# A change to a kernel

A Trainium2 kernel in raw Bass. Each change is traced through the code before it is run; then its result is given, and at the end why.

## The inputs

From the reference program:

~~~python
D_MODEL = 1024
BATCH = 1
SEQ = 512
DEPTH = 2
CTX_LEN = 256
GRID_W = 64
HEAD_DIM = 64
N_HEADS_A = (D_MODEL // 2) // HEAD_DIM
N_KV_A = N_HEADS_A // 4
GQA_GROUP = N_HEADS_A // N_KV_A
WINDOW = 128
BLOCK = 128
BAND = BLOCK + 2 * WINDOW
CONV_CH = D_MODEL // 4
CONV_W = 3
DIFF_DIM = 32
N_HEADS_C = (D_MODEL // 4) // (2 * DIFF_DIM)
N_EXPERTS = 16
EXPERT_FF = D_MODEL
CAPACITY_FACTOR = 2
ROPE_THETA = 10000.0
EPS = 1e-6
NEG_INF = -1e30
A_Q = N_HEADS_A * HEAD_DIM
A_KV = N_KV_A * HEAD_DIM
C_QK = N_HEADS_C * 2 * DIFF_DIM
C_V = N_HEADS_C * 2 * DIFF_DIM
PROJ_SPLITS = (A_Q, A_KV, A_KV, CONV_CH, CONV_CH, CONV_CH, C_QK, C_QK, C_V)
PROJ_DIM = A_Q + 2 * A_KV + 3 * CONV_CH + 2 * C_QK + C_V
MIX_DIM = A_Q + CONV_CH + C_V
kernel_name = 'hybrid_parallel_heads_ec_moe_dit'
_drawn_inputs = setup_inputs
def setup_inputs(seed: int = 0) -> dict:
    key = jax.random.key(seed)
    ks = jax.random.split(key, 20)
    D = D_MODEL
    f32 = jnp.float32
    def nrm(k, shape, s):
        return jax.random.normal(k, shape, f32) * s
    return {
        'x': nrm(ks[0], (BATCH, SEQ, D), 1.0),
        'c': nrm(ks[1], (BATCH, D), 1.0),
        'ctx': nrm(ks[2], (BATCH, CTX_LEN, D), 1.0),
        'c_ctx': nrm(ks[3], (D,), 1.0),
        'w_ada': nrm(ks[4], (DEPTH, D, 6 * D), 0.5 * D ** -0.5),
        'b_ada': nrm(ks[5], (DEPTH, 6 * D), 0.02),
        'norm1': 1.0 + nrm(ks[6], (DEPTH, D), 0.02),
        'norm2': 1.0 + nrm(ks[7], (DEPTH, D), 0.02),
        'w_in': nrm(ks[8], (DEPTH, D, PROJ_DIM), D ** -0.5),
        'w_out': nrm(ks[9], (DEPTH, MIX_DIM, D), MIX_DIM ** -0.5),
        'attn_sink': nrm(ks[10], (DEPTH, N_HEADS_A), 0.5),
        'conv_w': nrm(ks[11], (DEPTH, CONV_W, CONV_CH), CONV_W ** -0.5),
        'diff_lambda': nrm(ks[12], (DEPTH, 4, DIFF_DIM), 0.1),
        'diff_subln': 1.0 + nrm(ks[13], (DEPTH, 2 * DIFF_DIM), 0.02),
        'router': nrm(ks[14], (DEPTH, D, N_EXPERTS), D ** -0.5),
        'w_gate': nrm(ks[15], (DEPTH, N_EXPERTS, D, EXPERT_FF), D ** -0.5),
        'w_up': nrm(ks[16], (DEPTH, N_EXPERTS, D, EXPERT_FF), D ** -0.5),
        'w_down': nrm(ks[17], (DEPTH, N_EXPERTS, EXPERT_FF, D), EXPERT_FF ** -0.5),
        'norm_final': 1.0 + nrm(ks[18], (D,), 0.02),
    }
def setup_inputs(seed=0):
    import zlib
    import numpy as np
    out = dict(_drawn_inputs(seed))
    spreads = {}
    factors = {'norm1': 5.367,
     'norm2': 6.235,
     'attn_sink': 8.0,
     'diff_subln': 190.915,
     'norm_final': 23.819,
     'diff_lambda': 2.739}
    for name, (base, spread) in spreads.items():
        noise = np.random.default_rng([zlib.crc32(name.encode()), seed]).standard_normal(out[name].shape)
        drawn = base * np.exp(spread * noise) if base else spread * noise
        out[name] = __import__('jax').numpy.asarray(drawn.astype(out[name].dtype))
    for name, factor in factors.items():
        out[name] = (out[name] * factor).astype(out[name].dtype)
    return out
~~~

## The kernel

This version passes the check below. Parts that the changes do not touch are left out, as marked.

~~~python
import math
from contextlib import ExitStack
import numpy as np
import concourse.bass as bass
from concourse import mybir
F32 = mybir.dt.float32
F32R = mybir.dt.float32r
BF16 = mybir.dt.bfloat16
U32 = mybir.dt.uint32
ALU = mybir.AluOpType
ACT = mybir.ActivationFunctionType
AX_X = mybir.AxisListType.X
P = 128
# ... lines 14 to 19 left out
HEAD = 64
DIFF = 32
CAPACITY_FACTOR = 2
CONV_W = 3
SMALL_LOADS = 10
def rope_tables(seq):
# ... lines 26 to 37 left out
    tab = np.concatenate(parts, 1)
    return np.ascontiguousarray(tab.reshape(seq // P, P, -1).transpose(1, 0, 2))
def by_partition(w, rows, cols=None):
# ... lines 41 to 46 left out
def build_program(nc, x, c, ctx, c_ctx, w_ada, b_ada, norm1, norm2, w_in, w_out, attn_sink, conv_w,
                  diff_lambda, diff_subln, router, w_gate, w_up, w_down, norm_final, rope, out):
    DEPTH, D = norm1.shape
    PROJ = 256 * w_in.shape[1]
    SEQ, CTX = x.shape[1], ctx.shape[1]
    NX, NC = SEQ // P, CTX // P
    NB = NX + NC
    T = NB * P
    KD = D // P
    NE = router.shape[2]
    F = w_gate.shape[5]
    KF = F // P
    CAPX, CAPC = CAPACITY_FACTOR * SEQ // NE, CAPACITY_FACTOR * CTX // NE
    CAP = CAPX + CAPC
# ... lines 61 to 69 left out
    def sb(name, shape, dt=F32):
        return es.enter_context(nc.sbuf_tensor(name, shape, dt))
    def sem(name):
        return es.enter_context(nc.semaphore(name))
# ... lines 74 to 78 left out
    BIG = 7680
# ... lines 80 to 107 left out
    n_x = [area(BIG + 8448 + D * n, D) for n in range(3)]
    n_n = [area(BIG + 8448 + 3072 + D * n, D) for n in range(2)]
    n_j = area(BIG + 8448 + 5120, D)
    o_x = [area(BIG + D * n, D) for n in range(3)]
    o_n = [area(BIG + 3072 + D * n, D) for n in range(2)]
    o_h = [area(BIG + 5120 + D * n, 8, P) for n in range(2)]
    g1row = [area(BIG + 7168, D), area(BIG + 8192, D)]
    o_t = area(BIG + 9216, D)
    xg = area(BIG + 10240, D)
    sg = area(BIG + 12032, F)
    hrow = area(BIG + 13056, F)
    yg = area(BIG + 14080, D)
    work = area(BIG + 16128, SEQ)
    g2row = area(BIG + 16640, D)
    sqd = kd
    xs = [area(BIG + 5120 + 8 * CAP * n, 8, CAP) for n in range(2)]
    hTs = area(BIG + 5120 + 16 * CAP, 6, P)
    ident = sb("ident", [P, P])
    identb = sb("identb", [P, P], BF16)
# ... lines 127 to 133 stand in the diff
    pack = sb("pack", [P, 62])
    bcol = sb("bcol", [P, DEPTH, 48])
    cs = sb("cs", [P, KD, 32])
    modrow = sb("modrow", [P, 512])
    modsum = sb("modsum", [P, 4, 2])
    mod = sb("mod", [P, DEPTH, 48, 2])
    acol = sb("acol", [P, DEPTH, 2, KD, 2])
    sinkb = sb("sinkb", [P, DEPTH, HW])
    lamr = arena[:, 2 * P:2 * P + DEPTH * 4 * DIFF]
    lamp = sb("lamp", [P, DEPTH, 2, DIFF])
    lam2 = sb("lam2", [P, DEPTH, 2])
    nlam = sb("nlam", [P, DEPTH])
    sublc = sb("sublc", [P, DEPTH])
    stat = sb("stat", [P, 3, NB])
    smx = sb("smx", [P, 3, 8])
# ... lines 149 to 160 stand in the diff
    gcur = sb("gcur", [P, 2])
    gidx = sb("gidx", [CAP, 1], U32)
    sidx = sb("sidx", [P, 2], U32)
    perch = sb("perch", [1, 5, 2])
    psum = es.enter_context(nc.psum_tensor("psum", [P, 4096], F32))
    def bank(b, n=512, off=0):
        return psum[:, b * 512 + off:b * 512 + off + n]
# ... lines 168 to 195 left out
    free = sem("ring_free")
    landed = [sem(f"ring_landed{s}") for s in range(RING)]
    def slot(n, k):
        return ring[:, n % RING, :].rearrange("p (k m) -> p k m", k=k)
    def arrive(e, n):
        e.wait_ge(landed[n % RING], 16 * (n // RING + 1))
# ... lines 202 to 222 left out
    def dlink(e, ins):
        chains["d"] += 1
        ins.then_inc(dch, 1)
        e.wait_ge(dch, chains["d"])
    def alink(e, ins):
        chains["a"] += 1
        ins.then_inc(ach, 1)
        e.wait_ge(ach, chains["a"])
    def plink(e, ins):
        chains["p"] += 1
        ins.then_inc(pch, 1)
        e.wait_ge(pch, chains["p"])
    def nq(l):
        return NB if l < DEPTH - 1 else NX
# ... lines 237 to 285 left out
    def signals(l):
        n = nq(l)
        s = dict.fromkeys("xn rt nt hd ha kvc ta ke vdc tb kde".split(), NB)
        s |= dict.fromkeys("pa pb".split(), NB - 1)
        s |= dict.fromkeys("rope ropeb".split(), NX)
        s |= dict.fromkeys("qe qde x1 ort orc oxn ot od oa lg".split(), n)
        s |= dict.fromkeys("S nm exp".split(), 16 * n)
        s |= dict.fromkeys("rc scaled T c4".split(), 8 * n)
        s |= dict.fromkeys("rl first".split(), 4 * n)
        s |= dict.fromkeys("AV mix".split(), 6 * n)
        s |= dict(dnorm=2 * n)
        s |= dict(cm=6 if l < DEPTH - 1 else 3, cx=3, ce=conv_results(l, 99))
# ... lines 298 to 304 stand in the diff
        s |= {f"{name}{j}": 16 * len(range(j, n, 3)) for j in range(3) for name in ("ox", "stx")}
        s |= {f"stn{j}": 16 * len(range(j, n, 2)) for j in range(2)}
        return s
    SIGNALS = [signals(l) for l in range(DEPTH)]
    stage_sem = {name: sem(name) for name in SIGNALS[0]}
    class Layer:
        def __init__(self, l):
            self.base = {name: sum(SIGNALS[j][name] for j in range(l)) for name in stage_sem}
        def __getitem__(self, name):
            return stage_sem[name]
        def __call__(self, name, value):
            return stage_sem[name], value + self.base[name]
    LS = [Layer(l) for l in range(DEPTH)]
    def mixc(k):
        return convo[:, k - 4, :] if k in (4, 5) else hT[:, k, :]
    def toks(b):
        return slice(b * P, (b + 1) * P)
    def stream(b):
        return 0 if b < NX else 1
# ... lines 324 to 338 left out
    def done_o(l, t):
        return LS[l]("po", t + 1) if t < nq(l) - 1 else (free, where[("wout", l)] + 4)
# ... lines 341 to 358 left out
    def _(sp):
        def load(n):
            if n >= RING:
                sp.wait_ge(free, n - RING + 1)
            src, k = units[n]
            sp.dma_start(slot(n, k), src).then_inc(landed[n % RING], 16)
        n = 0
        sp.wait_ge(s_cload, 16 * SMALL_LOADS)
        for l in range(DEPTH):
            base = where[("exp", l)]
            while n < base:
# ... lines 370 to 372 left out
                if n == where[("wout", 0)]:
                    for m, (src, k) in enumerate(ada_stream):
                        if m < ADA_SLOTS:
                            sp.wait_ge(free, ADA_SLOT + m + 1)
                        else:
                            sp.wait_ge(ada_free, m - ADA_SLOTS + 1)
                        sp.dma_start(slot(ADA_SLOT + m % ADA_SLOTS, k), src).then_inc(ada_landed[m % ADA_SLOTS], 16)
# ... lines 380 to 383 left out
            def load_matrix(which, expert, e, m0):
                for q in range(4):
                    m = base + m0 + q
                    sp.wait_ge(free, unit_no(l, e, m0 + q) + (1 - RING))
                    src = wv[which][expert, q] if isinstance(expert, int) else wv[which][bass.ds(expert, 1), q]
                    sp.dma_start(slot(m, 2), src).then_inc(landed[m % RING], 16)
# ... lines 390 to 398 left out
            n = base + UNITS_E * NE
    @block.gpsimd
    def _(pool):
        pool.memset(ident[:], 0.0)
        pool.memset(identb[:], 0.0)
        pool.memset(masks[:], 0.0)
        pool.memset(sel[:], 0.0)
# ... lines 406 to 414 stand in the diff
                               pattern=[[-1, P]], channel_multiplier=1)
        pool.affine_select(out=masks[:, 0, :], in_=masks[:, 0, :], compare_op=ALU.is_ge, fill=MASKED, base=0,
                           pattern=[[1, P]], channel_multiplier=-1)
        pool.affine_select(out=masks[:, 1, :], in_=masks[:, 1, :], compare_op=ALU.is_ge, fill=MASKED, base=0,
# ... lines 419 to 425 stand in the diff
            def rows(b):
                if l == 0:
                    return x[0, toks(b), :] if b < NX else ctx[0, (b - NX) * P:(b - NX + 1) * P, :]
                return res[toks(b), :]
            if l:
                pool.wait_ge(*LS[l - 1]("sc", 16 * NE))
                pool.wait_ge(*LS[l - 1]("sk", 16 * NE))
            pool.dma_start(ropet, rope).then_inc(L["tab"], 16)
            for t in range(NB):
                if t >= 3:
                    pool.wait_ge(*L("xn", t - 2))
                pool.dma_start(n_x[t % 3], rows(t)).then_inc(L[f"nx{t % 3}"], 16)
            for st in ATT[l]:
                if st.kind == "D":
# ... lines 440 to 442 left out
                    pool.tensor_scalar(p0, p0, smx[:, 2, u % 8:u % 8 + 1], None, ALU.mult).then_inc(L["first"], 1)
            tq = nq(l) * P
            pool.wait_ge(*L("mix", 2 * nq(l)))
            pool.tensor_tensor(sqd[:, :, 0:tq], dout[:, :, 0:tq], dout[:, :, 0:tq], ALU.mult).then_inc(L["dsq"], 1)
            pool.wait_ge(*L("AV", 6 * nq(l)))
            for t in range(3):
                pool.dma_start(o_x[t % 3], rows(t)).then_inc(L[f"ox{t % 3}"], 16)
            for t in range(nq(l)):
                pool.wait_ge(*L("x1", t + 1))
                pool.dma_start(res[toks(t), :], o_x[t % 3]).then_inc(L[f"stx{t % 3}"], 16)
                pool.wait_ge(*L("oxn", t + 1))
                pool.dma_start(xnd[toks(t), :], o_n[t % 2]).then_inc(L[f"stn{t % 2}"], 16)
                if t + 3 < nq(l):
                    pool.wait_ge(*L(f"stx{t % 3}", 16 * (t // 3 + 1)))
                    pool.dma_start(o_x[t % 3], rows(t + 3)).then_inc(L[f"ox{t % 3}"], 16)
            for j in range(3):
                pool.wait_ge(*L(f"stx{j}", 16 * len(range(j, nq(l), 3))))
            for j in range(2):
                pool.wait_ge(*L(f"stn{j}", 16 * len(range(j, nq(l), 2))))
            n_tok = CAP if l < DEPTH - 1 else CAPX
            pool.wait_ge(*L("ri", 1))
# ... lines 464 to 490 left out
            with pool.Fori(0, NE - 2) as e:
                pool.wait_ge(*L("gat", e * 16 + 32))
                pool.wait_ge(*L("xt", e + 2))
                pool.tensor_copy(gidx[0:n_tok, :], iT[0:n_tok, bass.ds(e + 2, 1)]).then_inc(L["gi"], 1)
# ... lines 495 to 498 left out
                pool.tensor_copy(sidx[:, 0:1], jT[:, 0, bass.ds(e, 1)]).then_inc(L["gi"], 1)
                if both:
                    pool.tensor_copy(sidx[:, 1:2], jT[:, 1, bass.ds(e, 1)]).then_inc(L["gi"], 1)
# ... lines 502 to 520 left out
        pool.dma_start(g1row[0], norm_final.rearrange("(a n) -> a n", a=1).broadcast_to([P, D])).then_inc(s_nf, 16)
        for t in range(3):
            pool.dma_start(o_x[t], res[toks(t), :]).then_inc(f_in[t % 3], 16)
        for t in range(NX):
            pool.wait_ge(f_out, t + 1)
            pool.dma_start(out[0, toks(t), :], o_x[t % 3]).then_inc(s_end, 16)
            if t + 3 < NX:
                pool.wait_ge(s_end, 16 * (t + 1))
                pool.dma_start(o_x[t % 3], res[toks(t + 3), :]).then_inc(f_in[t % 3], 16)
        pool.wait_ge(s_end, 16 * NX)
    @block.scalar
    def _(act):
# ... lines 533 to 545 left out
        for l in range(DEPTH):
            act.dma_start(rout[:, l], router[l].rearrange("(k p) e -> p k e", p=P)).then_inc(s_rout, 16)
# ... lines 548 to 554 left out
        for l in range(DEPTH):
# ... lines 556 to 563 left out
            for i in range(NB + 2):
                if i < NB:
# ... lines 566 to 568 left out
                    for k in range(4, 8):
                        ins = act.activation(hT[:, k, toks(t)], bank(1, P, (k - 4) * P), ACT.Identity,
                                             bias=mod[:, l, k, s:s + 1], scale=acol[:, l, 0, k, s:s + 1])
# ... lines 572 to 574 left out
                if 1 <= i <= NB:
# ... lines 576 to 590 left out
                    act.activation(v_sb[:, t, :], bank(kb, P, P), ACT.Copy).then_inc(L["kvc"], 1)
                if i >= 2:
                    t = i - 2
                    if t < nq(l):
                        act.wait_ge(*L("ta", t + 1))
                        act.activation(qT[:, :, toks(t)], bank(6).rearrange("p (a m) -> p a m", a=4), ACT.Copy,
                                       scale=HEAD ** -0.5).then_inc(L["qe"], 1)
            for i in range(NB + 1):
# ... lines 599 to 608 left out
                if i >= 1 and i - 1 < nq(l):
                    t = i - 1
                    act.wait_ge(*L("tb", t + 1))
                    act.activation(qdT[:, :, toks(t)], bank(6, 256).rearrange("p (a m) -> p a m", a=2), ACT.Copy,
                                   scale=DIFF ** -0.5).then_inc(L["qde"], 1)
            act.wait_ge(*L("ropeb", NX))
            act.wait_ge(*L("tb", NB))
            steps = ATT[l]
            def exponent(st, x):
# ... lines 618 to 622 left out
                act.activation(prob[u % NPROB][:, 0:st.width], psum[:, s0:s0 + st.width], ACT.Exp,
                               bias=smx[:, 0, u % 8:u % 8 + 1], accum_out=smx[:, 1, u % 8:u % 8 + 1]
                               ).then_inc(L["exp"], 1)
            for i in range(len(steps) + 2):
                j, part = conv_piece(l, i - 1)
                if part in ("high", "ctx") and j < 2:
                    act.wait_ge(*conv_done(l, j, part))
                    at, n = (1, SEQ) if part == "high" else (PADX + 1, CTX)
                    act.activation(upad[:, j, at:at + n], bank(6, n), ACT.Copy).then_inc(L["ce"], 1)
# ... lines 632 to 634 left out
                if i >= 2:
# ... lines 636 to 638 left out
                        act.wait_ge(*L("AV", reader_before(l, st.i)))
                    for x, buf in enumerate(st.pt):
                        at, n = turned_at(st, x), len(st.blocks)
                        ins = act.activation(PT[buf][:, 0:n, :],
                                             psum[:, at:at + n * P].rearrange("p (a m) -> p a m", a=n), ACT.Copy)
                    ins.then_inc(L["c4"], 1)
                    if i >= 4 and sums_here(l, steps[i - 4]):
# ... lines 646 to 676 stand in the diff
                act.activation(sg[:, 0:n_col], psum[:, 1024:1024 + n_col], ACT.Silu).then_inc(L["silu"], 1)
            for e, _ in body_experts(act):
                silu(e, unit_no(l, e, UP) if isinstance(e, int) and e == 0
                     else unit_no(l, e, GATE + 4 - UNITS_E))
            silu(NE - 1, unit_no(l, NE - 1, GATE + 4 - UNITS_E))
        for t in range(NX):
            act.wait_ge(f_in[t % 3], 16 * (t // 3 + 1))
            alink(act, act.activation(o_n[t % 2], o_x[t % 3], ACT.Square, accum_out=stat[:, 0, t:t + 1]))
            act.activation(stat[:, 1, t:t + 1], stat[:, 0, t:t + 1], ACT.Sqrt, bias=eps[:], scale=1.0 / D
                           ).then_inc(f_rms, 1)
    @block.tensor
    def _(pe):
        mm, tr = pe.matmul, pe.transpose
        pe.wait_ge(s_const, 1)
        pe.wait_ge(s_cload, 16 * SMALL_LOADS)
        tr(bank(0, 62), packr, ident[0:62, 0:62])
        tr(bank(1, 96), packb, ident[0:96, 0:96]).then_inc(s_pack, 1)
        pe.wait_ge(s_cs, 1)
        def ada_mm(gi, at=0):
# ... lines 696 to 698 left out
            for h in range(2):
# ... lines 700 to 709 left out
                ins.then_inc(free if gi < 4 else ada_free, 1)
# ... lines 711 to 720 left out
        for l in range(DEPTH):
            L = LS[l]
            last = l == DEPTH - 1
            for i in range(NB + 2):
# ... lines 725 to 735 left out
                if 1 <= i <= NB:
# ... lines 737 to 739 left out
                    if t >= 2:
                        pe.wait_ge(*L("kvc", t - 1))
                        pe.wait_ge(*L("rope", min(t - 1, NX)))
                    for j in range(3):
# ... lines 744 to 751 left out
                        if t == (NX if last and j < 2 else NB) - 1:
                            ins.then_inc(free, 1)
                        elif j == 2:
                            ins.then_inc(L["pa"], 1)
                if i >= 2:
# ... lines 757 to 768 left out
                    tr(bank(7, P, P), rk[t % 2][:, P:2 * P], ident[:]).then_inc(L["ta"], 1)
            for i in range(NB + 1):
                if i < NB:
# ... lines 772 to 774 left out
                    else:
                        pe.wait_ge(*L("vdc", t - 1))
                        pe.wait_ge(*L("ropeb", min(t - 1, NX)))
                    for j in range(3):
# ... lines 779 to 790 left out
                        if t == (NX if last and j < 1 else NB) - 1:
                            ins.then_inc(free, 1)
# ... lines 793 to 816 left out
            def scores(st):
# ... lines 818 to 829 left out
                for at, n, k0 in pieces:
                    for x in range(2):
                        s0 = scores_at(st, x) + at
                        if st.kind == "D":
                            g = 2 * st.n + x
                            rows, c = slice(32 * (g % 4), 32 * (g % 4) + 32), g // 4
                            q, key = qdT[rows, c, toks(st.b)], kd[rows, c, k0:k0 + n]
                        else:
                            rows = slice(64 * x, 64 * x + 64)
# ... lines 839 to 854 left out
            def beside(i):
                j, part = conv_piece(l, i)
                if part:
# ... lines 858 to 862 left out
                    t0, n, ks = dict(low=(0, SEQ, range(4)), high=(0, SEQ, range(4, 8)), ctx=(SEQ, CTX, range(8)))[part]
# ... lines 864 to 866 left out
                    if cc and part == conv_pieces(l)[-1][1]:
                        ins.then_inc(free, 1)
                    elif part != "low":
                        ins.then_inc(L["cm" if part == "high" else "cx"], 1)
# ... lines 871 to 890 left out
            def values(st):
# ... lines 892 to 908 left out
                for n, kb in enumerate(st.blocks):
                    for x in range(2):
# ... lines 911 to 914 left out
                        ins = mm(psum[64 * x:64 * x + 64, a0:a0 + P], v, PT[bufs[x]][:, n, :], start=n == 0,
# ... lines 916 to 921 left out
            for i in range(len(steps) + 3):
# ... lines 923 to 925 left out
                if i >= 3 and steps[i - 3].closes and steps[i - 3].kind == "D":
                    values(steps[i - 3])
                if 2 <= i < len(steps) + 2:
                    turn(steps[i - 2])
                if i >= 3 and steps[i - 3].kind == "W":
                    values(steps[i - 3])
            pe.wait_ge(*L("mix", 6 * nq(l)))
            for r in range(1 if last else 2):
                for k in range(KD):
# ... lines 935 to 1002 stand in the diff
                for k in range(KD):
                    ins = tr(bank(0, CAP, k * P), xg[0:CAP, k * P:(k + 1) * P], ident[0:CAP, 0:CAP])
                ins.then_inc(L["xt"], 1)
            def product(e, m0, b, lhs, lhs_c, between=None):
                for q in range(4):
                    if q == 2 and between:
                        between(e)
                    m = base + m0 + q
                    pe.wait_ge(landed[m % RING], e * 16 + 16 * (m // RING + 1))
                    for kk in range(2):
                        k = 2 * q + kk
                        w = slot(m, 2)[:, kk, :]
                        if last:
                            for n in range(2):
                                ins = mm(psum[64 * n:64 * n + 64, b * 512:(b + 1) * 512], lhs(k),
                                         w[:, n * 512:(n + 1) * 512], start=k == 0, stop=k == KD - 1)
                        else:
                            for n in range(2):
                                for g in range(2):
                                    r0 = 64 * n + 32 * g
# ... lines 1023 to 1027 left out
                    ins.then_inc(free, 1)
# ... lines 1029 to 1044 left out
            for e, par in body_experts(pe, written_out=not last):
# ... lines 1046 to 1050 left out
                pe.wait_ge(*L("hs", e + 1))
                product(e, DOWN, 6, latent_mid, context_mid)
            e = NE - 1
            product(e, UP, 4, latent_in(1), context_in(1))
            turn_gated(e)
            pe.wait_ge(*L("hs", e + 1))
            product(e, DOWN_LAST, 6, latent_mid, context_mid)
# ... lines 1058 to 1063 stand in the diff
        dve.wait_ge(s_pack, 1)
        dve.tensor_copy(bcol[:].rearrange("p l k -> p (l k)"), bank(1, 96))
        dlink(dve, dve.tensor_copy(pack[:], bank(0, 62)))
        for l in range(DEPTH):
            ts(sublc[:, l:l + 1], pack[:, 60 + l:61 + l], 1.0 - lam_init(l), None, ALU.mult)
        lv = lamr.rearrange("p (a two d) -> p a two d", two=2, d=DIFF)
        dlink(dve, tt(lamp[:].rearrange("p l j d -> p (l j) d"), lv[:, :, 0, :], lv[:, :, 1, :], ALU.mult))
        dve.sem_inc(s_packc, 1)
        dve.tensor_reduce(lam2[:].rearrange("p l j -> p (l j)"), lamp[:].rearrange("p l j d -> p (l j) d"),
                          axis=AX_X, op=ALU.add).then_inc(s_lamx, 1)
        dve.wait_ge(s_lam, 1)
        for l in range(DEPTH):
            stt(nlam[:, l:l + 1], lam2[:, l, 1:2], lam_init(l), lam2[:, l, 0:1], ALU.subtract, ALU.subtract)
        def ada_row(gi, b=0):
# ... lines 1078 to 1080 left out
            if gi < 4:
                dve.wait_ge(free, where[("ada", l, g)] + 2)
# ... lines 1083 to 1085 left out
        def ada_col(gi, b=1):
# ... lines 1087 to 1090 left out
            tt(mod[:, l, 4 * g:4 * g + 4, :], modsum[:],
               bcol[:, l, 4 * g:4 * g + 4].unsqueeze(2).broadcast_to([P, 4, 2]), ALU.add).then_inc(s_col, 1)
            if g in (3, 9):
                which = 0 if g == 3 else 1
                dve.wait_ge(s_col, gi + 1)
                c0 = 8 if g == 3 else 32
                n0 = 16 + 16 * which + 8 * l
                stt(acol[:, l, which], mod[:, l, c0:c0 + 8, :], 1.0,
                    pack[:, n0:n0 + 8].unsqueeze(2).broadcast_to([P, 8, 2]), ALU.add, ALU.mult).then_inc(s_acol, 1)
# ... lines 1100 to 1113 left out
        for l in range(DEPTH):
            L = LS[l]
            last = l == DEPTH - 1
            dve.wait_ge(*L("tab", 16))
            def normed(t):
# ... lines 1119 to 1122 left out
                ts(n_n[t % 2], n_x[t % 3], stat[:, 2, t:t + 1], None, ALU.mult).then_inc(L["xn"], 1)
            normed(0)
            for i in range(NB + 2):
# ... lines 1126 to 1134 left out
                if 1 <= i <= NB and i - 1 < NX:
# ... lines 1136 to 1139 left out
                    tab = ropet[:, t, 0:2 * HEAD]
# ... lines 1141 to 1160 left out
            for i in range(NB + 1):
# ... lines 1162 to 1165 left out
                if i < NX:
# ... lines 1167 to 1172 left out
                    dve.wait_ge(*(L("ropeb", t) if t else L("rope", NX)))
# ... lines 1174 to 1177 left out
                    tt(rq[t % 2], rq[t % 2], rtmp, ALU.add).then_inc(L["ropeb"], 1)
# ... lines 1179 to 1192 left out
            def mixed(st):
                dve.wait_ge(*L("AV", st.pair + 1))
                a0 = values_at(st)
                if sums_here(l, st):
                    dve.tensor_copy(dms[:, 0, 0:nq(l)].rearrange("p t c h -> p (t c h)"),
                                    psum[:, a0 + 256:a0 + 256 + 4 * nq(l)]).then_inc(L["dss"], 1)
                if gain_chunk(l, st):
                    t, cc = gain_chunk(l, st)
                    stt(hT[:, 6 + cc, toks(t)], dout[:, cc, toks(t)], sublc[:, l:l + 1], psum[:, a0 + P:a0 + 2 * P],
                        ALU.mult, ALU.mult).then_inc(L["dnorm"], 1)
                dve.tensor_copy((dout[:, st.n // 2, :] if st.kind == "D" else mixc(st.n))[:, toks(st.b)],
                                psum[:, a0:a0 + P]).then_inc(L["mix"], 1)
# ... lines 1205 to 1226 left out
            for i in range(len(steps) + 4):
# ... lines 1228 to 1236 left out
                if i >= 6 and sums_here(l, steps[i - 6]):
                    dve.wait_ge(*L("drt", 1))
                    dve.reciprocal(dms[:, 2, 0:nq(l)], dms[:, 1, 0:nq(l)]).then_inc(L["dsr"], 1)
                if i < len(steps):
                    maximum(steps[i], 0)
                if 1 <= i <= len(steps):
# ... lines 1243 to 1245 left out
                    dve.reciprocal(smx[:, 2, u:u + 2], smx[:, 1, u:u + 2]).then_inc(L["rc"], 1)
                if i < len(steps):
                    maximum(steps[i], 1)
                if 1 <= i <= len(steps) and steps[i - 1].kind == "D":
# ... lines 1250 to 1253 left out
                    tt(r, r, nlam[:, l:l + 1], ALU.mult).then_inc(L["rl"], 1)
                if 1 <= i <= len(steps):
# ... lines 1256 to 1258 left out
                    if st.kind == "D":
                        dve.wait_ge(*L("rl", st.i + 1))
                        dve.wait_ge(*L("first", st.i + 1))
                        stt(p0, p1, smx[:, 2, u + 1:u + 2], p0, ALU.mult, ALU.add).then_inc(L["scaled"], 1)
                    else:
                        dve.wait_ge(*L("rc", st.i + 1))
                        ts(p0, p0, smx[:, 2, u:u + 1], None, ALU.mult)
                        ts(p1, p1, smx[:, 2, u + 1:u + 2], None, ALU.mult).then_inc(L["scaled"], 1)
                if i >= 3 and i - 3 < len(steps) and steps[i - 3].closes and steps[i - 3].kind == "D":
                    mixed(steps[i - 3])
                if part in ("high", "ctx") and j // 2 == 1:
                    taps(j, part, i - 1)
# ... lines 1271 to 1297 stand in the diff
            lgt = bank(6, nb * NE).rearrange("p (b e) -> p b e", e=NE)
            av = aff[:, 0:nb, :]
            def per_block(col):
                return affm[:, col, 0:nb].unsqueeze(2).broadcast_to([P, nb, NE])
            dve.wait_ge(*L("lg", nb))
            dlink(dve, dve.tensor_reduce(affm[:, 0, 0:nb], lgt, axis=AX_X, op=ALU.max))
            tt(av, lgt, per_block(0), ALU.subtract).then_inc(L["asub"], 1)
# ... lines 1305 to 1339 stand in the diff
            def rows_in(e, par):
                dve.wait_ge(*L("xt", e + 1))
                for s, a, b in parts:
                    ins = tt(xs[par][:, :, a:b], turned[:, :, a:b],
                             acol[:, l, 1, :, s:s + 1].broadcast_to([P, 8, b - a]), ALU.mult)
                ins.then_inc(L["xm"], 1)
                dve.wait_ge(*L("xm", e + 1))
                for s, a, b in parts:
                    ins = tt(xs[par][:, :, a:b], xs[par][:, :, a:b],
                             mod[:, l, 24:32, s:s + 1].broadcast_to([P, 8, b - a]), ALU.add)
                ins.then_inc(L["xs"], 1)
            def gated(e, units_done):
                dve.wait_ge(free, units_done)
                dve.wait_ge(*L("silu", e + 1))
                tt(hrow[:, 0:n_col], psum[:, 2048:2048 + n_col], sg[:, 0:n_col], ALU.mult).then_inc(L["he"], 1)
            def hidden_out(e):
                dve.wait_ge(*L("th", e + 1))
                dve.tensor_copy(hTs[:, 0:n_col // P, :], psum[:, 0:n_col].rearrange("p (f m) -> p f m", m=P)
                                ).then_inc(L["hs"], 1)
            def rows_out(e, units_done):
                dve.wait_ge(*L("yf", e + 1))
                dve.tensor_copy(gcur[:, 0:n_set], gT[:, 0:n_set, e] if isinstance(e, int)
# ... lines 1362 to 1367 stand in the diff
                ins.then_inc(L["yg"], 1)
            rows_in(0, 0)
            for e, par in body_experts(dve):
                if not (isinstance(e, int) and e == 0):
                    rows_out(e - 1, unit_no(l, e, DOWN + 4 - UNITS_E))
                rows_in(e + 1, 1 - par)
                gated(e, unit_no(l, e, UP + 4))
# ... lines 1375 to 1382 left out
        for t in range(NX):
            dve.wait_ge(f_rms, t + 1)
            dlink(dve, dve.reciprocal(stat[:, 2, t:t + 1], stat[:, 1, t:t + 1]))
            stt(o_x[t % 3], o_x[t % 3], stat[:, 2, t:t + 1], g1row[0], ALU.mult, ALU.mult).then_inc(f_out, 1)
# ... lines 1387 to 1406 left out
~~~

## The check

Each version is built for the chip and then run in the instruction-level simulator with its race detector on. The run must end, and the outputs must be finite and agree with the reference within bounds. A version can fail by a data race, a semaphore race, a deadlock, NaN or inf, wrong values, a read of memory that it has not written, or a refusal by the build. The simulator fills memory that was never written with NaN and refuses most reads of bytes that still belong to an earlier tile. The race detector takes semaphore waits and drains, with what follows from them, as order. Queue order serves between TensorE's matmuls and transposes, except in the row-tile case below; on another engine it does not order a compute instruction's write after an earlier compute instruction's read, whatever the distance. It also counts as data races, when nothing orders them, two engines on one PSUM bank and 32-partition quadrant, reads included; two matmuls from different row tiles of one tiling mode into one bank and quadrant; and two Pool instructions in which different Q7 cores both read or both write the same 16 partitions, the cores being counted from each operand's start partition. A wait on an engine's compute instruction covers its earlier compute instructions. Most reads of SBUF or PSUM bytes last written under another tensor's name are refused, padding included.

## Change 1, to the kernel above

~~~diff
--- before.py
+++ after.py
@@ -127,7 +127,8 @@
     masks = sb("masks", [P, 2, P], BF16)
     halves = sb("halves", [P, 2])
     dms = sb("dms", [P, 3, NB, 2, 2])
-    sel = sb("sel", [48, NE])
+    LISTS = 80
+    sel = sb("sel", [LISTS, NE])
     eps = sb("eps", [P, 1])
     packr = arena[0:62, 0:P]
     packb = arena[0:96, P:2 * P]
@@ -149,12 +150,16 @@
     rout = sb("rout", [P, DEPTH, KD, NE])
     aff = sb("aff", [P, NB, NE])
     affm = sb("affm", [P, 2, NB])
-    aff48 = sb("aff48", [P, NX, 48])
-    vals = sb("vals", [48, CAPX])
-    idx = sb("idx", [48, CAPX], U32)
-    vpad = sb("vpad", [48, P])
-    ipad = sb("ipad", [48, P])
-    hpad = sb("hpad", [48, P])
+    afft = sb("afft", [P, 2, 96])
+    vals = sb("vals", [LISTS, CAPX])
+    idx = sb("idx", [LISTS, CAPX], U32)
+    vpad = sb("vpad", [LISTS, P])
+    ipad = sb("ipad", [LISTS, P])
+    high = sb("high", [P, 2 * NE])
+    first = sb("first", [P, NE])
+    apart = sb("apart", [P, NE])
+    token = sb("token", [P, NE])
+    spread = sb("spread", [P, 4])
     gT = sb("gT", [P, 2, NE])
     iT = sb("iT", [CAP, NE], U32)
     jT = sb("jT", [P, 2, NE], U32)
@@ -298,7 +303,7 @@
         s |= dict.fromkeys("dsq dss drt dsr asub aexp aff aT pad rows ri".split(), 1)
         s |= dict.fromkeys("xt xm xs gc silu he th hs yg".split(), NE)
         gates = 3 if l < DEPTH - 1 else 2
-        s |= dict(tab=16, gx=gates, gxe=gates, po=n - 1,
+        s |= dict(tab=16, gx=gates, gxe=gates - 1, g2e=1, po=n - 1,
                   gat=16 * NE, sc=16 * NE, sk=16 * NE if l < DEPTH - 1 else 0, yf=NE + 1,
                   gi=gates * (NE - 2))
         s |= {f"nx{j}": 16 * len(range(j, NB, 3)) for j in range(3)}
@@ -406,9 +411,8 @@
         pool.memset(eps[:], EPS)
         pool.memset(cs[:], 0.0)
         pool.memset(vpad[:], 0.0)
-        pool.memset(hpad[:], 0.0)
         pool.memset(perch[:], 0.0)
-        pool.memset(aff48[:], -1.0)
+        pool.memset(afft[:], -1.0)
         plink(pool, pool.memset(ipad[:], 0.0))
         for t in (ident, identb):
             pool.affine_select(out=t[:], in_=t[:], compare_op=ALU.not_equal, fill=1.0, base=0,
@@ -419,7 +423,9 @@
                            pattern=[[-1, P]], channel_multiplier=1)
         plink(pool, pool.affine_select(out=sel[:], in_=sel[:], compare_op=ALU.not_equal, fill=1.0, base=0,
                                        pattern=[[-1, NE]], channel_multiplier=1))
-        pool.affine_select(out=sel[:], in_=sel[:], compare_op=ALU.not_equal, fill=1.0, base=-32,
+        plink(pool, pool.affine_select(out=sel[:], in_=sel[:], compare_op=ALU.not_equal, fill=1.0, base=-32,
+                                       pattern=[[-1, NE]], channel_multiplier=1))
+        pool.affine_select(out=sel[:], in_=sel[:], compare_op=ALU.not_equal, fill=1.0, base=-64,
                            pattern=[[-1, NE]], channel_multiplier=1).then_inc(s_const, 1)
         for l in range(DEPTH):
             L = LS[l]
@@ -646,31 +652,29 @@
                         act.wait_ge(*L("dss", 1))
                         act.activation(dms[:, 1, 0:nq(l)], dms[:, 0, 0:nq(l)], ACT.Sqrt, bias=eps[:]).then_inc(L["drt"], 1)
             act.wait_ge(s_acol, 2 * l + 2)
-            for i in range(nq(l) + 1):
-                if i < nq(l):
-                    t = i
-                    act.wait_ge(*L("x1", t + 1))
-                    if t >= 2:
-                        act.wait_ge(*L("ot", t - 1))
-                        act.wait_ge(*L(f"stn{t % 2}", 16 * (t // 2)))
-                    alink(act, act.activation(o_n[t % 2], o_x[t % 3], ACT.Square, accum_out=stat[:, 0, t:t + 1]))
-                    act.activation(stat[:, 1, t:t + 1], stat[:, 0, t:t + 1], ACT.Sqrt, bias=eps[:], scale=1.0 / D
-                                   ).then_inc(L["ort"], 1)
-                if i >= 1:
-                    t, s = i - 1, stream(i - 1)
-                    act.wait_ge(*L("ot", t + 1))
-                    if t >= 2:
-                        act.wait_ge(*L("lg", t - 1))
-                    for k in range(4, 8):
-                        ins = act.activation(o_h[t % 2][:, k, :], bank(5, P, (k - 4) * P), ACT.Identity,
-                                             bias=mod[:, l, 24 + k, s:s + 1], scale=acol[:, l, 1, k, s:s + 1])
-                    ins.then_inc(L["oa"], 1)
-                if i < nq(l):
-                    t = i
-                    act.wait_ge(*L("orc", t + 1))
-                    act.activation(o_n[t % 2], o_x[t % 3], ACT.Copy, scale=stat[:, 2, t:t + 1]).then_inc(L["oxn"], 1)
+            for t in range(nq(l)):
+                s = stream(t)
+                act.wait_ge(*L("x1", t + 1))
+                if t >= 2:
+                    act.wait_ge(*L("ot", t - 1))
+                    act.wait_ge(*L(f"stn{t % 2}", 16 * (t // 2)))
+                alink(act, act.activation(o_n[t % 2], o_x[t % 3], ACT.Square, accum_out=stat[:, 0, t:t + 1]))
+                act.activation(stat[:, 1, t:t + 1], stat[:, 0, t:t + 1], ACT.Sqrt, bias=eps[:], scale=1.0 / D
+                               ).then_inc(L["ort"], 1)
+                act.wait_ge(*L("orc", t + 1))
+                act.activation(o_n[t % 2], o_x[t % 3], ACT.Copy, scale=stat[:, 2, t:t + 1]).then_inc(L["oxn"], 1)
+                act.wait_ge(*L("ot", t + 1))
+                if t >= 2:
+                    act.wait_ge(*L("lg", t - 1))
+                for k in range(4, 8):
+                    ins = act.activation(o_h[t % 2][:, k, :], bank(5, P, (k - 4) * P), ACT.Identity,
+                                         bias=mod[:, l, 24 + k, s:s + 1], scale=acol[:, l, 1, k, s:s + 1])
+                ins.then_inc(L["oa"], 1)
             act.wait_ge(*L("asub", 1))
             act.activation(aff[:, 0:nq(l), :], aff[:, 0:nq(l), :], ACT.Exp).then_inc(L["aexp"], 1)
+            act.wait_ge(*L("gx", 2 if l == DEPTH - 1 else 3))
+            n_col = 512 if l == DEPTH - 1 else 768
+            act.activation(g2row[:, 0:n_col], psum[:, 0:n_col], ACT.Copy).then_inc(L["g2e"], 1)
             n_col = 512 if l == DEPTH - 1 else 768
             def silu(e, units_done):
                 act.wait_ge(free, units_done)
@@ -935,68 +939,76 @@
                     ins = mm(bank(4 + 2 * r, P, k * P), mod[:, l, 16 + k, r:r + 1].broadcast_to([P, P]), ident[:],
                              start=True, stop=True)
                 ins.then_inc(L["gx"], 1)
-            pe.wait_ge(*L("gxe", 1))
-            for k in range(KD):
-                r0, c0 = 64 * (k // 4), 2048 + (k % 4) * P
-                ins = mm(psum[r0:r0 + CAPX, c0:c0 + P], mod[:, l, 40 + k, 0:1].broadcast_to([P, CAPX]),
-                         ident[:], start=True, stop=True)
-            if not last:
+            def second_gates():
+                pe.wait_ge(*L("x1", nq(l) - 1))
                 for k in range(KD):
-                    r0, c0 = 32 * (k // 2), 2560 + (k % 2) * P
-                    ins = mm(psum[r0:r0 + CAPC, c0:c0 + P], mod[:, l, 40 + k, 1:2].broadcast_to([P, CAPC]),
+                    r0, c0 = 64 * (k // 4), (k % 4) * P
+                    ins = mm(psum[r0:r0 + CAPX, c0:c0 + P], mod[:, l, 40 + k, 0:1].broadcast_to([P, CAPX]),
                              ident[:], start=True, stop=True)
-            ins.then_inc(L["gx"], 1)
+                if not last:
+                    for k in range(KD):
+                        r0, c0 = 32 * (k // 2), 512 + (k % 2) * P
+                        ins = mm(psum[r0:r0 + CAPC, c0:c0 + P], mod[:, l, 40 + k, 1:2].broadcast_to([P, CAPC]),
+                                 ident[:], start=True, stop=True)
+                ins.then_inc(L["gx"], 1)
             wo = where[("wout", l)]
             pe.wait_ge(*L("dnorm", 2 * nq(l)))
             if l == 0:
                 pe.wait_ge(s_rout, 16 * DEPTH)
-            for i in range(nq(l) + 2):
+            def mixed_rows(t, ks):
+                for k in ks:
+                    if t == 0 and k % 2 == 0:
+                        arrive(pe, wo + k // 2)
+                    for n in range(2):
+                        ins = mm(bank(2 * (t % 2) + n), mixc(k)[:, toks(t)], slot(wo + k // 2, 2)[:, k % 2, n * 512:(n + 1) * 512],
+                                 start=k == 0, stop=k == KD - 1)
+                    if t == nq(l) - 1 and k % 2 == 1:
+                        ins.then_inc(free, 1)
+                if t < nq(l) - 1 and ks[-1] == KD - 1:
+                    ins.then_inc(L["po"], 1)
+            def turned_rows(t):
+                pe.wait_ge(*L("oxn", t + 1))
+                if t == 0:
+                    pe.wait_ge(*L("gxe", 1 if last else 2))
+                else:
+                    pe.wait_ge(*L("od", t))
+                    pe.wait_ge(*L("oa", t))
+                for k in range(KD):
+                    ins = tr(bank(4, P, k * P), o_n[t % 2][:, k * P:(k + 1) * P], ident[:])
+                ins.then_inc(L["ot"], 1)
+            def logits(t):
+                pe.wait_ge(*L("od", t + 1))
+                pe.wait_ge(*L("oa", t + 1))
+                for k in range(KD):
+                    ins = mm(bank(6, NE, t * NE), o_h[t % 2][:, k, :], rout[:, l, k, :], start=k == 0, stop=k == KD - 1)
+                ins.then_inc(L["lg"], 1)
+            for i in range(nq(l) + 1):
                 if i < nq(l):
-                    t = i
-                    if t >= 2:
-                        pe.wait_ge(*L("x1", t - 1))
-                    for k in range(KD):
-                        if t == 0 and k % 2 == 0:
-                            arrive(pe, wo + k // 2)
-                        for n in range(2):
-                            ins = mm(bank(2 * (t % 2) + n), mixc(k)[:, toks(t)], slot(wo + k // 2, 2)[:, k % 2, n * 512:(n + 1) * 512],
-                                     start=k == 0, stop=k == KD - 1)
-                        if t == nq(l) - 1 and k % 2 == 1:
-                            ins.then_inc(free, 1)
-                    if t < nq(l) - 1:
-                        ins.then_inc(L["po"], 1)
-                if 1 <= i <= nq(l):
-                    t = i - 1
-                    pe.wait_ge(*L("oxn", t + 1))
-                    if t == 0:
-                        pe.wait_ge(*L("gxe", 2 if last else 3))
-                    else:
-                        pe.wait_ge(*L("od", t))
-                        pe.wait_ge(*L("oa", t))
-                    for k in range(KD):
-                        ins = tr(bank(4, P, k * P), o_n[t % 2][:, k * P:(k + 1) * P], ident[:])
-                    ins.then_inc(L["ot"], 1)
-                if i >= 2:
-                    t = i - 2
-                    pe.wait_ge(*L("od", t + 1))
-                    pe.wait_ge(*L("oa", t + 1))
-                    for k in range(KD):
-                        ins = mm(bank(6, NE, t * NE), o_h[t % 2][:, k, :], rout[:, l, k, :], start=k == 0, stop=k == KD - 1)
-                    ins.then_inc(L["lg"], 1)
-            NR = NE if last else 48
+                    if i >= 2:
+                        pe.wait_ge(*L("x1", i - 1))
+                    mixed_rows(i, range(0, 4))
+                else:
+                    second_gates()
+                if i >= 1:
+                    turned_rows(i - 1)
+                if i < nq(l):
+                    mixed_rows(i, range(4, 6))
+                if i >= 1:
+                    logits(i - 1)
+                if i < nq(l):
+                    mixed_rows(i, range(6, 8))
+            NR = 48 if last else LISTS
             pe.wait_ge(*L("aff", 1))
-            for b in range(NX):
-                ins = tr(psum[0:NR, 3584 + b * P:3584 + (b + 1) * P], aff48[:, b, 0:NR], ident[:])
+            for b in range(2):
+                ins = tr(psum[0:NR, 3584 + b * P:3584 + (b + 1) * P], afft[:, b, 0:NR], ident[:])
             ins.then_inc(L["aT"], 1)
             pe.wait_ge(*L("pad", 1))
-            mm(bank(7, NE), vpad[0:NE, :], sel[0:NE, :], start=True, stop=True)
-            mm(bank(7, NE, NE), hpad[0:NE, :], sel[0:NE, :], start=True, stop=True)
-            if not last:
-                mm(bank(6, NE), vpad[32:48, :], sel[32:48, :], start=True, stop=True)
-                mm(bank(6, NE, NE), hpad[32:48, :], sel[32:48, :], start=True, stop=True)
-            mm(psum[0:CAP, 3584 + 2 * NE:3584 + 3 * NE], ipad[0:NR, 0:CAP], sel[0:NR, :], start=True, stop=True
-               ).then_inc(L["rows"], 1)
+            for n, r0 in enumerate((0, 32) if last else (0, 32, 64)):
+                mm(bank(7, NE, 2 * n * NE), vpad[r0:r0 + NE, :], sel[r0:r0 + NE, :], start=True, stop=True)
+                ins = mm(bank(7, NE, (2 * n + 1) * NE), ipad[r0:r0 + NE, :], sel[r0:r0 + NE, :], start=True, stop=True)
+            ins.then_inc(L["rows"], 1)
             pe.wait_ge(*L("ri", 1))
+            pe.wait_ge(*L("g2e", 1))
             base = where[("exp", l)]
             def turn_rows(e):
                 pe.wait_ge(*L("gat", e * 16 + 16))
@@ -1058,6 +1070,12 @@
     @block.vector
     def _(dve):
         tt, ts, stt = dve.tensor_tensor, dve.tensor_scalar, dve.scalar_tensor_tensor
+        dve.memset(spread[:, 0:1], 2.0)
+        dve.memset(spread[:, 2:3], 4.0)
+        for h in range(2):
+            dve.memset(spread[64 * h:64 * h + 64, 1:2], float(h))
+        for j in range(4):
+            dve.memset(spread[32 * j:32 * j + 32, 3:4], float(4 * SEQ + j))
         dlink(dve, dve.memset(halves[:], 0.0))
         for h in range(2):
             dve.memset(halves[64 * h:64 * h + 64, h:h + 1], 1.0 / HEAD)
@@ -1271,27 +1289,23 @@
             for r in range(1 if last else 2):
                 dve.wait_ge(*L("gx", r + 1))
                 dve.tensor_copy(g1row[r], bank(4 + 2 * r, D)).then_inc(L["gxe"], 1)
-            dve.wait_ge(*L("gx", 2 if last else 3))
             n_col = 512 if last else 768
-            dve.tensor_copy(g2row[:, 0:n_col], psum[:, 2048:2048 + n_col]).then_inc(L["gxe"], 1)
-            for i in range(nq(l) + 1):
-                if i < nq(l):
-                    t = i
-                    dve.wait_ge(*done_o(l, t))
-                    dve.wait_ge(*L(f"ox{t % 3}", 16 * (t // 3 + 1)))
-                    dlink(dve, tt(o_t, bank(2 * (t % 2), D), g1row[stream(t)], ALU.mult))
-                    tt(o_x[t % 3], o_x[t % 3], o_t, ALU.add).then_inc(L["x1"], 1)
-                    dve.wait_ge(*L("ort", t + 1))
-                    dve.reciprocal(stat[:, 2, t:t + 1], stat[:, 1, t:t + 1]).then_inc(L["orc"], 1)
-                if i >= 1:
-                    t, s = i - 1, stream(i - 1)
-                    dve.wait_ge(*L("ot", t + 1))
-                    if t >= 2:
-                        dve.wait_ge(*L("lg", t - 1))
-                    for k in range(4):
-                        ins = ts(o_h[t % 2][:, k, :], bank(4, P, k * P), acol[:, l, 1, k, s:s + 1],
-                                 mod[:, l, 24 + k, s:s + 1], ALU.mult, ALU.add)
-                    ins.then_inc(L["od"], 1)
+            dve.wait_ge(*L("gxe", 1 if last else 2))
+            for t in range(nq(l)):
+                s = stream(t)
+                dve.wait_ge(*done_o(l, t))
+                dve.wait_ge(*L(f"ox{t % 3}", 16 * (t // 3 + 1)))
+                dlink(dve, tt(o_t, bank(2 * (t % 2), D), g1row[s], ALU.mult))
+                tt(o_x[t % 3], o_x[t % 3], o_t, ALU.add).then_inc(L["x1"], 1)
+                dve.wait_ge(*L("ort", t + 1))
+                dve.reciprocal(stat[:, 2, t:t + 1], stat[:, 1, t:t + 1]).then_inc(L["orc"], 1)
+                dve.wait_ge(*L("ot", t + 1))
+                if t >= 2:
+                    dve.wait_ge(*L("lg", t - 1))
+                for k in range(4):
+                    ins = ts(o_h[t % 2][:, k, :], bank(4, P, k * P), acol[:, l, 1, k, s:s + 1],
+                             mod[:, l, 24 + k, s:s + 1], ALU.mult, ALU.add)
+                ins.then_inc(L["od"], 1)
             if last:
                 dve.memset(xg[CAPX:CAP, :], 0.0)
             nb = nq(l)
@@ -1305,35 +1319,46 @@
             dve.wait_ge(*L("aexp", 1))
             dlink(dve, dve.tensor_reduce(affm[:, 0, 0:nb], av, axis=AX_X, op=ALU.add))
             dlink(dve, dve.reciprocal(affm[:, 1, 0:nb], affm[:, 0, 0:nb]))
-            if not last:
-                tt(aff48[:, 0:NC, 32:48], aff[:, NX:NB, :],
-                   affm[:, 1, NX:NB].unsqueeze(2).broadcast_to([P, NC, NE]), ALU.mult)
-            tt(aff48[:, :, 0:NE], aff[:, 0:NX, :], affm[:, 1, 0:NX].unsqueeze(2).broadcast_to([P, NX, NE]),
-               ALU.mult).then_inc(L["aff"], 1)
-            NR = NE if last else 48
-            wk = work[0:NR, :]
+            for n in range(2 if last else 3):
+                ins = tt(afft[:, :, 32 * n:32 * n + NE], aff[:, 2 * n:2 * n + 2, :],
+                         affm[:, 1, 2 * n:2 * n + 2].unsqueeze(2).broadcast_to([P, 2, NE]), ALU.mult)
+            ins.then_inc(L["aff"], 1)
+            NR = 48 if last else LISTS
+            wk = work[0:NR, 0:2 * P]
             dve.wait_ge(*L("aT", 1))
-            dlink(dve, dve.tensor_copy(wk, psum[0:NR, 3584:4096]))
+            dlink(dve, dve.tensor_copy(wk, psum[0:NR, 3584:3584 + 2 * P]))
             for r in range(CAPX // 8):
                 v8, i8 = vals[0:NR, 8 * r:8 * r + 8], idx[0:NR, 8 * r:8 * r + 8]
                 dlink(dve, dve.max(v8, wk))
                 dlink(dve, dve.max_index(i8, v8, wk))
                 dlink(dve, dve.match_replace(wk, v8, wk, -1.0))
-            for h in range(2):
-                dve.tensor_copy(vpad[0:NE, 64 * h:64 * h + 64], vals[0:NE, :])
-                ts(hpad[0:NE, 64 * h:64 * h + 64], idx[0:NE, :], 2.0, float(h), ALU.mult, ALU.add)
-            if not last:
-                for j in range(4):
-                    dve.tensor_copy(vpad[32:48, 32 * j:32 * j + 32], vals[32:48, 0:CAPC])
-                    ts(hpad[32:48, 32 * j:32 * j + 32], idx[32:48, 0:CAPC], 4.0, float(4 * SEQ + j), ALU.mult, ALU.add)
-                ts(ipad[32:48, CAPX:CAP], idx[32:48, 0:CAPC], float(SEQ), None, ALU.add)
-            dve.tensor_copy(ipad[0:NE, 0:CAPX], idx[0:NE, :]).then_inc(L["pad"], 1)
+            def copies(ap, n):
+                return ap.unsqueeze(1).broadcast_to([NE, P // n, n])
+            for pad, lists in ((vpad, vals), (ipad, idx)):
+                dve.tensor_copy(pad[0:NE, :].rearrange("p (h c) -> p h c", h=2), copies(lists[0:NE, :], CAPX))
+                ins = ts(pad[32:48, :].rearrange("p (h c) -> p h c", h=2), copies(lists[32:48, ::-1], CAPX),
+                         float(2 * P) if pad is ipad else 0.0, None, ALU.add)
+                if not last:
+                    ins = dve.tensor_copy(pad[64:80, :].rearrange("p (h c) -> p h c", h=4),
+                                          copies(lists[64:80, 0:CAPC], CAPC))
+            ins.then_inc(L["pad"], 1)
             n_set = 1 if last else 2
             dve.wait_ge(*L("rows", 1))
-            for s in range(n_set):
-                dve.tensor_copy(gT[:, s, :], bank(7 - s, NE))
-                dve.tensor_copy(jT[:, s, :], bank(7 - s, NE, NE))
-            dve.tensor_copy(iT[:, 0:NE], psum[0:CAP, 3584 + 2 * NE:3584 + 3 * NE]).then_inc(L["ri"], 1)
+            low_v, low_i, ctx_v, ctx_i = [bank(7, NE, n * NE) for n in (0, 1, 4, 5)]
+            dlink(dve, dve.tensor_copy(high[:], bank(7, 2 * NE, 2 * NE)))
+            tt(first[:], low_v, high[:, 0:NE], ALU.is_ge)
+            dlink(dve, tt(apart[:], low_i, high[:, NE:2 * NE], ALU.subtract))
+            dlink(dve, tt(apart[:], apart[:], first[:], ALU.mult))
+            dlink(dve, tt(token[:], high[:, NE:2 * NE], apart[:], ALU.add))
+            ins = dve.tensor_copy(iT[0:CAPX, :], token[0:CAPX, :])
+            if not last:
+                ins = ts(iT[CAPX:CAP, :], ctx_i[CAPX:CAP, :], float(SEQ), None, ALU.add)
+            ins.then_inc(L["ri"], 1)
+            tt(gT[:, 0, :], low_v, high[:, 0:NE], ALU.max)
+            ts(jT[:, 0, :], token[:], spread[:, 0:1], spread[:, 1:2], ALU.mult, ALU.add)
+            if not last:
+                dve.tensor_copy(gT[:, 1, :], ctx_v)
+                ts(jT[:, 1, :], ctx_i, spread[:, 2:3], spread[:, 3:4], ALU.mult, ALU.add)
             dve.wait_ge(*L("ri", 1))
             parts = [(0, 0, CAPX)] if last else [(0, 0, CAPX), (1, CAPX, CAP)]
             turned = psum[:, 0:1024].rearrange("p (k m) -> p k m", k=8)
@@ -1362,6 +1387,8 @@
                                 else gT[:, 0:n_set, bass.ds(e, 1)]).then_inc(L["gc"], 1)
                 dve.wait_ge(*L("gc", e + 1))
                 dve.wait_ge(free, units_done)
+                if isinstance(e, int) and e == 0:
+                    dve.wait_ge(*L("g2e", 1))
                 ins = stt(yg[:, 0:512], bank(6), gcur[:, 0:1], g2row[:, 0:512], ALU.mult, ALU.mult)
                 if not last:
                     ins = stt(yg[:, 512:768], bank(7, 256), gcur[:, 1:2], g2row[:, 512:768], ALU.mult, ALU.mult)
~~~

### Trace

1. Hunks in order, with NX=4, NC=2, NB=6, NE=16, CAPX=64, CAPC=32, CAP=96.
 - `LISTS = 80`; `sel` grows from 48 to 80 rows.
 - `aff48`, `hpad` go; `afft` [P,2,96], `high`, `first`, `apart`, `token`, `spread` come; `vals`, `idx`, `vpad`, `ipad` grow to 80 rows.
 - Signals: `gxe` becomes `gates - 1`, new `g2e=1`.
 - Pool: memsets follow the names; a third `affine_select` on `sel`, base -64.
 - Scalar: the norm loop is flattened; the `g2row` copy moves here from DVE, from banks 0 and 1.
 - Tensor: second gates move after the output product, to banks 0 and 1; the product is split into k 0-3, 4-5, 6-7 around transposes (banks 4, 5) and logits (bank 6); routing transposes use two blocks; list spreading becomes six matmuls into bank 7.
 - Vector: `spread` memsets, flattened loop, three lists of 256 tokens, a merge, new `iT`, `gT`, `jT` writes, a `g2e` wait.

2. Set-up. `sel` gets ones where p = e, e+32 and e+64; the first two selects are each chained by `plink`, and the last carries `s_const`. `vpad`, `ipad` and `afft` are memset in full before any read. `spread` columns 0 and 2 are written on all partitions, column 1 in halves from 0 and 64, column 3 in quarters from 0, 32, 64, 96; `dlink(dve, dve.memset(halves[:], 0.0))` follows and covers them. Per partition, 768+512 bytes leave with `aff48` and `hpad`; `afft` brings 768 and the merge tensors 128+64+64+64+16 = 336. Space shrinks by 176 bytes.

3. Does the output loop deadlock? Layer 0, i=0: three parts of t=0 into banks 0, 1, then `po`=1. DVE writes `x1`=1, ACT `ort`, DVE `orc`, ACT `oxn`=1. i=1: k 0-3 of t=1 into banks 2, 3; `turned_rows(0)` needs `oxn` 1 and `gxe` 2, both reachable, and `gxe` 2 also frees banks 4 to 7. k 4-5 follow; `logits(0)` needs `od` 1 and `oa` 1, which follow `ot` 1; k 6-7 give `po`=2. DVE, having sent `od` 1, takes t=1. Middle trip i=3: `x1` 2 means banks 2, 3 were read for t=1; `turned_rows(2)` needs `oxn` 3, from `po` 3 sent at the end of i=2, plus `od` 2 and `oa` 2. At t=5, k odd sends `free` instead of `po`, as `done_o` expects. Last i=6: `second_gates`, `turned_rows(5)`, `logits(5)`. No cycle. ACT rewrites `o_n[t % 2]` only after `ot` t-1 and the store's semaphore, and both writers of `o_h[t % 2]` wait `lg` t-1.

4. Are banks 0, 1 free at `second_gates`? It waits `x1` 5 in layer 0, so t=4, the last user of those banks, is read; t=5 sits in banks 2, 3. In layer 1, `x1` 3 covers t=2. The matmuls have K=128 and split only columns (starts 0, 64 or 0, 32, 64, 96), so one row tile serves. ACT waits `gx` 3 (or 2) and reads 768 (or 512) columns, all written on 128 partitions. The next PE write to bank 0, `tr(bank(0, CAP, k * P), ...)`, comes after `pe.wait_ge(*L("g2e", 1))`. Counts: `gx` 3/2, `gxe` 2/1, `g2e` 1, as declared.

5. Does DVE read `g2row` before ACT writes it, if `rows_out` for expert 0 gets an e that is not an int? The body of `body_experts` is left out. PE waits `g2e` before its first `xt`, and DVE's `dve.wait_ge(*L("xt", e + 1))` in `rows_in` precedes `rows_out`, so the order follows transitively in either case.

6. Affinities. n=0,1,2 multiplies aff blocks 2n, 2n+1 into columns 32n to 32n+15; layer 1 stops at n=1, blocks 0-3. The transpose output [80,128] per b puts token 128b+p of each half in row 32n+e. Gap columns hold -1, so every byte is written. `wk` is [80,256] or [48,256]; eight chained rounds give sorted lists of 64.

7. Is the merge right? Lists in rows 32-47 are written reversed with 256 added to the index, so slot i faces high slot 63-i; the larger of each pair over i forms the top 64 of the union. `token = high_i + first*(low_i - high_i)` picks the matching index. Copies are [16,2,64] and [16,4,32], matching both sides. Start partitions are 0, 32, 64. `jT` is 2·token+h, and for context 4·idx+2048+j, as the old `hpad` gave. `iT[64:96]` takes context slots 0-31 plus 512. Values hold on paper.

8. `gT` and `jT` are now written after the `ri` increment; is the DVE read of `gT` ordered? `dve.wait_ge(*L("xm", e + 1))` waits on a later DVE instruction and covers them. For Pool's `jT` read the waits just before `sidx` are left out (495-498), so nothing is concluded there.

9. The spreading matmuls. In layer 0 the loop runs r0 = 0, 32, 64:
 `mm(bank(7, NE, 2 * n * NE), vpad[r0:r0 + NE, :], sel[r0:r0 + NE, :], ...)` and the `ipad` twin.
 Every output is 128 partitions of bank 7: columns 0-15 and 16-31, then 32-47 and 48-63, then 64-79 and 80-95. Each contraction is 16 rows, starting at partition 0, 32 or 64. The Trainium skill's TensorE page takes the row tile from where the operands start in SBUF, in 32-row strips, so these are row tiles 0, 32 and 64 with the same K=16, M=128 shape.

10. Do the disjoint columns, or queue order, save this? The PSUM page says different row tiles may not access one bank at the same time and that software must synchronise them; a collision is by bank and quadrant, not by address. The check states queue order does not serve across row tiles and counts two such matmuls in one bank and quadrant as a race. Between the n=0 pair and the n=1 pair there is no wait at all; `pe.wait_ge(*L("pad", 1))` stands before all six, and `rows` is sent only by the last. All four quadrants overlap.

11. Did the removed code meet the same condition? Its rows 0-15 went to `bank(7, ...)` and its rows 32-47 to `bank(6, ...)`, read back through `bank(7 - s, ...)`. The only other write to bank 7 was `ipad[0:NR, 0:CAP]`, K=48 from partition 0, which in layer 0 is too tall for a 32-row tile and so is not another row tile of that mode. The old split kept row tiles in separate banks; the new loop drops it. Layer 1 repeats the clash with r0 = 0 and 32.

12. The earlier parts close: set-up, output loop, gates and top-k are ordered, and the merge is arithmetically sound. The certain fault is step 9's, present in the first layer on every schedule: matmuls from row tiles 0, 32 and 64 write one PSUM bank on the same quadrants with nothing between them. The residual doubt is how the builder assigns a tile to a 16-row fp32 contraction. The forecast is a data race reported on bank 7.

Verdict before the run: it fails with a data race (chance of passing: 7 in 100).

### Result

The version failed with a data race.

~~~text
PsumBankConflict: PSUM bank conflict (core 0): PE WRITE(psum) and the earlier PE WRITE(psum) both use PSUM bank 7, partitions 0-31, and nothing orders them: the earlier instruction is PE instruction #1894 and engine PE is only synchronized with PE instructions through #1892. PSUM collision: two Tensor Engine matmuls from different row tiles (stationary operands at SBUF partitions 0 and 32, tiling mode 32x128) write the same PSUM bank quadrant (partitions 0-127 and 0-127) without ordering. The PE array runs different row tiles of one tiling mode concurrently; on trn2 this is NRT error 1004 (PSUM_COLLISION) at 4 or more fp32 columns per matmul and silently wrong sums at 1-2 columns.
Prior Instruction I-4621 :  PE Matmult out=[dt.float32@psum_set+3600:[[4096, 128], [1, 16]]] in=[dt.float32@sel_set:[[16, 16], [1, 16]], dt.float32@ipad_set:[[128, 16], [1, 128]]] start_tensor_calc=True stop_tensor_calc=True tile_size=(32, 128) tile_position=(0, 0) 
Current Instruction I-4622 :  PE Matmult out=[dt.float32@psum_set+3616:[[4096, 128], [1, 16]]] in=[dt.float32@sel_set+512:[[16, 16], [1, 16]], dt.float32@vpad_set+4096:[[128, 16], [1, 128]]] start_tensor_calc=True stop_tensor_calc=True tile_size=(32, 128) tile_position=(32, 0) 
~~~

## Trying a fix

Step 9 found it: I-4621 (`ipad`, tile position (0, 0), column 3600) and I-4622 (`vpad`, tile position (32, 0), column 3616) share bank 7. A repair must separate all three row tiles; banks 7, 6 and 5 are free there, so no extra wait is needed.

~~~diff
--- before.py
+++ after.py
@@ -1005,6 +1005,6 @@
             pe.wait_ge(*L("pad", 1))
             for n, r0 in enumerate((0, 32) if last else (0, 32, 64)):
-                mm(bank(7, NE, 2 * n * NE), vpad[r0:r0 + NE, :], sel[r0:r0 + NE, :], start=True, stop=True)
-                ins = mm(bank(7, NE, (2 * n + 1) * NE), ipad[r0:r0 + NE, :], sel[r0:r0 + NE, :], start=True, stop=True)
+                mm(bank(7 - n, NE), vpad[r0:r0 + NE, :], sel[r0:r0 + NE, :], start=True, stop=True)
+                ins = mm(bank(7 - n, NE, NE), ipad[r0:r0 + NE, :], sel[r0:r0 + NE, :], start=True, stop=True)
             ins.then_inc(L["rows"], 1)
             pe.wait_ge(*L("ri", 1))
@@ -1345,6 +1345,6 @@
             n_set = 1 if last else 2
             dve.wait_ge(*L("rows", 1))
-            low_v, low_i, ctx_v, ctx_i = [bank(7, NE, n * NE) for n in (0, 1, 4, 5)]
-            dlink(dve, dve.tensor_copy(high[:], bank(7, 2 * NE, 2 * NE)))
+            low_v, low_i, ctx_v, ctx_i = [bank(b, NE, at) for b in (7, 5) for at in (0, NE)]
+            dlink(dve, dve.tensor_copy(high[:], bank(6, 2 * NE)))
             tt(first[:], low_v, high[:, 0:NE], ALU.is_ge)
             dlink(dve, tt(apart[:], low_i, high[:, NE:2 * NE], ALU.subtract))
~~~

Each row tile gets its own bank. Bank 6's logits are read before `aff`, and `logits` waits `oa` for ACT's last read of bank 5. The new risk is reuse while DVE still reads contexts after `ri`: the up product likely waits `xs`, the down product waits `hs`, both later on DVE. No count or space changes. What weighs against passing is a fault in the merge or in the `jT` reads that the early stop hid. Chance of passing: 83 in 100.

The patched version passed the check.

The pass confirms that one bank per row tile removes the conflict, and that nothing hidden behind it fails this check; the patched version was not run on a chip. The patch cures the fault, adds no wait and keeps the whole change. The forecast's account of reuse after `ri` leans on a left-out `xs` wait, marked there as likely. The two hunks passed together, and neither was tested alone.

## Why change 1 failed

The deciding rule is in the Trainium skill's PSUM page and in the message: matmuls from different row tiles of one tiling mode need software synchronisation when they write one bank and quadrant, and disjoint columns do not help. Before the change, the spreading of `vpad` and `hpad` was protected by its banks: rows 0-15 went to bank 7 and rows 32-47 to bank 6.

A chip would meet the collision as well: the message gives error 1004 at four or more fp32 columns, and these matmuls write 16. This kernel was not run on a chip.

The trace in hindsight. The forecast was right, by the right cause: steps 9 and 10 decided it.

Step 11 is false in "The only other write to bank 7 was `ipad[0:NR, 0:CAP]`": the removed block also held four transposes, `tr(psum[0:NR, 3584 + b * P:3584 + (b + 1) * P], ...)`, in bank 7, separated from the spreading matmuls by the `pad` wait. The finding does not depend on it.

Step 12's doubt about the tile given to a 16-row contraction is settled by the message: 32x128 at rows 0 and 32. Step 8 rightly left Pool's `jT` read open, since its waits are left out; the patched version passes with the `jT` writes still after `ri`.

To carry over. When a change gathers small-K matmuls whose stationary operands start in different 32-partition strips, check that no two row tiles of one tiling mode write the same PSUM bank and 32-partition quadrant without a semaphore wait or a drain that orders them; disjoint columns and queue order do not suffice.
